# A change to a kernel

A Trainium2 kernel in Tile. Each change is traced through the code before it is run; then its result is given, and at the end why.

## The inputs

From the reference program:

~~~python
D_MODEL = 1024
BATCH = 1
SEQ = 2048
DEPTH = 1
GRID_W = 64
CTX_LEN = 256
N_MIXERS = 2
N_A_LAYERS = (DEPTH + N_MIXERS - 1) // N_MIXERS
N_B_LAYERS = DEPTH // N_MIXERS
EPS = 1e-6
HG_EXPAND = 128
HG_HEADS = D_MODEL // HG_EXPAND
HG_DK = HG_EXPAND
HG_DV = D_MODEL // HG_HEADS
HG_F = HG_HEADS * HG_DK
CHUNK = 64
D_RNN = D_MODEL
LRU_BLOCKS = 4
LRU_BW = D_RNN // LRU_BLOCKS
LRU_CONV_W = 4
LRU_C = 8.0
D_FF = 2816
FFN_CONV_W = 3
kernel_name = "hybrid_hgrn2_rglru_convffn_prefix_dit"
_drawn_inputs = setup_inputs
def setup_inputs(seed: int = 0) -> dict:
    key = jax.random.key(seed)
    ks = iter(jax.random.split(key, 32))
    nrm = lambda shape, s: jax.random.normal(next(ks), shape, jnp.float32) * s
    D = D_MODEL
    a0 = jax.random.uniform(next(ks), (N_B_LAYERS, 2, D_RNN), jnp.float32, 0.9, 0.999)
    sig = a0 ** (1.0 / LRU_C)
    lam = jnp.log(sig) - jnp.log1p(-sig)
    return {
        "x": nrm((BATCH, SEQ, D), 1.0),
        "c": nrm((BATCH, D), 1.0),
        "ctx": nrm((BATCH, CTX_LEN, D), 1.0),
        "c_ctx": nrm((D,), 1.0),
        "w_ada": nrm((DEPTH, D, 6 * D), D ** -0.5),
        "b_ada": nrm((DEPTH, 6 * D), 0.02),
        "norm_g": 1.0 + nrm((DEPTH, 2, D), 0.02),
        "hg_w_in": nrm((N_A_LAYERS, D, 5 * D), D ** -0.5),
        "hg_lb_logits": nrm((N_A_LAYERS + 1, 2, HG_F), 0.1),
        "hg_gnorm": 1.0 + nrm((N_A_LAYERS, HG_DV), 0.02),
        "hg_w_out": nrm((N_A_LAYERS, D, D), D ** -0.5),
        "lru_w_in": nrm((N_B_LAYERS, D, 2 * D_RNN), D ** -0.5),
        "lru_conv_w": nrm((N_B_LAYERS, LRU_CONV_W, D_RNN), LRU_CONV_W ** -0.5),
        "lru_conv_b": nrm((N_B_LAYERS, D_RNN), 0.02),
        "lru_wa": nrm((N_B_LAYERS, 2, LRU_BLOCKS, LRU_BW, LRU_BW), LRU_BW ** -0.5),
        "lru_ba": nrm((N_B_LAYERS, 2, D_RNN), 0.02),
        "lru_wx": nrm((N_B_LAYERS, 2, LRU_BLOCKS, LRU_BW, LRU_BW), LRU_BW ** -0.5),
        "lru_bx": nrm((N_B_LAYERS, 2, D_RNN), 0.02),
        "lru_lambda": lam,
        "lru_w_out": nrm((N_B_LAYERS, D_RNN, D), D_RNN ** -0.5),
        "ffn_w_up": nrm((DEPTH, D, 2 * D_FF), D ** -0.5),
        "ffn_conv_w": nrm((DEPTH, FFN_CONV_W, 2 * D_FF), FFN_CONV_W ** -0.5),
        "ffn_conv_b": nrm((DEPTH, 2 * D_FF), 0.02),
        "ffn_w_down": nrm((DEPTH, D_FF, D), D_FF ** -0.5),
        "final_g": 1.0 + nrm((D,), 0.02),
    }
def setup_inputs(seed=0):
    import zlib
    import numpy as np
    out = dict(_drawn_inputs(seed))
    spreads = {}
    factors = {'ctx': 8.0,
     'c_ctx': 6.804,
     'norm_g': 3.368,
     'hg_lb_logits': 8.0,
     'hg_gnorm': 4.748,
     'ffn_conv_b': 5.261,
     'final_g': 2.82}
    for name, (base, spread) in spreads.items():
        noise = np.random.default_rng([zlib.crc32(name.encode()), seed]).standard_normal(out[name].shape)
        drawn = base * np.exp(spread * noise) if base else spread * noise
        out[name] = __import__('jax').numpy.asarray(drawn.astype(out[name].dtype))
    for name, factor in factors.items():
        out[name] = (out[name] * factor).astype(out[name].dtype)
    return out
~~~

## The kernel

This version passes the check below. Parts that the changes do not touch are left out, as marked.

~~~python
import heapq
import numpy as np
from contextlib import ExitStack
import concourse.bass as bass
import concourse.tile as tile
import concourse.bacc as bacc
from concourse import mybir
from concourse.bass_utils import run_bass_kernel_spmd
F32 = mybir.dt.float32
F32R = mybir.dt.float32r
BF16 = mybir.dt.bfloat16
U32 = mybir.dt.uint32
AF = mybir.ActivationFunctionType
OP = mybir.AluOpType
AX = mybir.AxisListType
PSUM = bass.MemoryType.PSUM
DRAM = bass.MemoryType.DRAM
D = 1024
T = 2048
TC = 256
NH = 8
KT = 8
NT = T // 128
# ... lines 24 to 27 left out
HT = NT // 2
# ... lines 29 to 32 left out
UT = 4
NS = 4 * UT
SEG = 33
def body(ctx, tc, a, out):
    nc = tc.nc
    pe, act, dve, pool, sp = nc.tensor, nc.scalar, nc.vector, nc.gpsimd, nc.sync
    cst = ctx.enter_context(tc.tile_pool(name="cst", bufs=1))
    dr = ctx.enter_context(tc.tile_pool(name="dr", bufs=1, space=DRAM))
    m_rows = [dr.tile([1, D], F32, name=f"m_row{i}") for i in range(4)]
    stash = [dr.tile([128, 2, NH, 2, 128], F32, name=f"stash{i}") for i in range(NT)]
    lat_d = [dr.tile([128, D], F32, name=f"lat{i}") for i in range(NT)]
    vec = cst.tile([128, V_N], F32, name="vec")
    sp.dma_start(vec, a["vecs"])
# ... lines 46 to 53 left out
    def rms_scale(dst, ss, n, width):
        dve.tensor_scalar(dst, ss, 1.0 / width, EPS, OP.mult, OP.add)
        pool.tensor_tensor(dst, dst, mhalf[:, 0:n], OP.pow)
    def split(h, l, src):
        act.activation(h, src, AF.Copy)
        dve.tensor_tensor(l, src, h.bitcast(F32), OP.subtract)
# ... lines 60 to 64 left out
    decb = small("decb", (128, NH, NT))
    def pool_(stack, name, bufs=1, **kw):
        return stack.enter_context(tc.tile_pool(name=name, bufs=bufs, reuse_waits="tile", **kw))
    def is_late(h, t):
        return h == NH - 1 and t == NT - 1
    def normalize(xt, junk, stp, on_act=False):
        ss = stp.tile([128, 1], F32, name="ss", tag="ss", bufs=2)
        rs = stp.tile([128, 1], F32, name="rs", tag="rs", bufs=2)
        act.activation(junk, xt, AF.Square, accum_out=ss)
        rms_scale(rs, ss, 1, D)
        if on_act:
            act.activation(xt, xt, AF.Copy, scale=rs)
        else:
            dve.tensor_scalar(xt, xt, rs, None, OP.mult)
    def transpose_mod(xt, hm, g, psp, A, B, tag, bufs, on_act):
# ... lines 80 to 83 left out
        for j in range(4):
            k = g * 4 + j
            if on_act:
                act.activation(hm[:, k, :], tp[:, j, :], AF.Identity, bias=B[:, k:k + 1],
                               scale=A[:, k:k + 1])
            else:
                dve.tensor_scalar(hm[:, k, :], tp[:, j, :], A[:, k:k + 1], B[:, k:k + 1],
                                  OP.mult, OP.add)
    ch = ctx.enter_context(ExitStack())
    rawp = pool_(ch, "rawp", 2)
    hp = pool_(ch, "hp")
    Sf = hp.tile([128, NH, 128], F32, name="Sf", tag="Sf", bufs=1)
    Sb = hp.tile([128, NH, 128], F32, name="Sb", tag="Sb", bufs=1)
    late = Sf[:, 0:4]
    c1 = ctx.enter_context(ExitStack())
    wp = pool_(c1, "wp", 4)
    hq = pool_(c1, "hq")
    fix = pool_(c1, "fix")
    gp = pool_(c1, "gp", 2)
    xp = pool_(c1, "xp")
    def place(i, shape, dt, name):
        return hp.tile(shape, dt, name=name, tag=f"place{i}", bufs=1)
# ... lines 106 to 112 stand in the diff
        return tok[u, kh]
    def put_tok(hm, t, kh):
        src = hm[:, 4 * kh:4 * kh + 4]
        j = t % UT
        if t < 0:
            b = cxt[:, kh, t + 2]
            split(b[:, 0], b[:, 1], src)
        elif t < HT:
            b = block(t // UT, kh)[:, j]
            split(b[:, 0], b[:, 1], src)
        else:
            b = xp.tile([128, 2, 4, 128], F32R, name="stg", tag="stg", bufs=1)
            split(b[:, 0], b[:, 1], src)
            sp.dma_start(tok_d[t // UT - 2][kh][:, j], b.bitcast(F32))
    def x_tile(xt, t):
        src, r = (a["x"], t) if t >= 0 else (a["ctx"], t + 2)
        sp.dma_start(xt, src[r * 128:(r + 1) * 128])
    def load_w(h, ty):
        raw = rawp.tile([128, D], F32, name="raw", tag="raw")
        sp.dma_start(raw, a["w_in"][h, ty])
        w = wp.tile([128, 2, KT, 128], F32R, name="w", tag="w")
        split(w[:, 0], w[:, 1], raw.rearrange("p (k n) -> p k n", k=KT))
        return w
    def load_x(xt, t):
        x_tile(xt, t)
        junk = xp.tile([128, D], F32, name="junk", tag="stg", bufs=1)
        normalize(xt, junk, gp, on_act=True)
    HEAD0 = (2, 1, 3, 0)
    staged = {}
    with ExitStack() as c0:
# ... lines 143 to 146 left out
        mps = [p0s.tile([2, 512], F32, name=f"mps{n}") for n in range(4)]
        ada = [place(i, [128, 4, D], F32, "wada") for i in range(4)]
        def early_x(t):
            tag = ("ke", "ke", "kd", "qp", "qp", "qi", "qi")[t + 2]
            staged[t] = gp.tile([128, D], F32, name="x0", tag=tag, bufs=1 if tag == "kd" else 2)
            load_x(staged[t], t)
        for k in range(KT):
            for i in range(2):
                n = 2 * k + i
                wt = ada[n // 4][:, n % 4]
                (sp if i else act).dma_start(
                    wt, a["w_ada"][k * 128:(k + 1) * 128, i * D:(i + 1) * D])
                for n in range(2):
                    pe.matmul(mps[2 * i + n], silv[:, k, :], wt[:, n * 512:(n + 1) * 512],
                              start=k == 0, stop=k == KT - 1)
# ... lines 162 to 174 stand in the diff
            dve.tensor_tensor(A1[i], mt[:, 8:16, i], vec[:, V_BA + 8:V_BA + 16], OP.add)
            dve.scalar_tensor_tensor(A1[i], A1[i], 1.0, vec[:, V_NG:V_NG + 8], OP.add, OP.mult)
        hms = [xp.tile([128, KT, 128], F32, name="hm", tag="hm", bufs=1),
               xp.tile([128, KT, 128], F32, name="hm", tag="xt", bufs=1),
               gp.tile([128, KT, 128], F32, name="hm", tag="S", bufs=1)]
        for g in range(2):
            for j, hm in enumerate(hms):
                t = j - 2
                m = 0 if t >= 0 else 1
                transpose_mod(staged[t], hm, g, p0s, A1[m], B1[m], "tr", 3, (g + j) % 2)
                put_tok(hm, t, g)
        with tc.issue_after(ada_done.ins):
            head0.update({ty: load_w(0, ty) for ty in HEAD0[2:]})
        for t in range(1, 5):
            early_x(t)
        l0, l1 = vec[:, V_LB:V_LB + 16], vec[:, V_LB + 16:V_LB + 32]
        lbw = gp.tile([128, 2, 128], F32, name="lbw", tag="so", bufs=2)
        mx, eb = lbw[:, 0, 0:16], lbw[:, 0, 16:48]
        e2 = lbw[:, 1, 0:32].rearrange("p (a b) -> p a b", a=2)
        pool.memset(eb, float(np.e))
        dve.tensor_tensor(mx, l0, l1, OP.max)
        dve.tensor_tensor(e2[:, 0], l0, mx, OP.subtract)
        dve.tensor_tensor(e2[:, 1], l1, mx, OP.subtract)
        e2f = e2.rearrange("p a b -> p (a b)")
        pool.tensor_tensor(e2f, eb, e2f, OP.pow)
        dve.tensor_tensor(mx, e2[:, 0], e2[:, 1], OP.add)
        dve.reciprocal(mx, mx)
        dve.tensor_tensor(lb, e2[:, 0], mx, OP.mult)
        dve.tensor_tensor(oml, e2[:, 1], mx, OP.mult)
    def gate_row(g, i, bias_col, p=rawp):
        sp.dma_start(g, m_rows[i].to_broadcast([128, D]))
        b = p.tile([128, D], F32, name="raw", tag="raw")
        sp.dma_start(b, a["b_ada"][:, bias_col:bias_col + D].to_broadcast([128, D]))
        dve.tensor_tensor(g, g, b, OP.add)
    wos = {}
    def w_out_part(v, k):
        i = 2 * (k // 4) + (v == "l")
        if i not in wos:
            wos[i] = place(i, [128, 4, D], F32R, "wo")
        return wos[i][:, k % 4]
    def mixer_scan():
        ps = pool_(c1, "ps", space=PSUM)
# ... lines 217 to 221 left out
                               compare_op=OP.is_ge, fill=0.0, base=blk - 1, channel_multiplier=-1)
        mf, mb = [fix.tile([128, 1, 128], F32, name=n) for n in ("mf", "mb")]
        for m, s in ((mf, 1), (mb, -1)):
            pool.memset(m, 1.0)
            q = m[:, 0].rearrange("p (a b) -> p a b", b=32)
            in_block(m[:, 0].rearrange("p (a c) -> p a c", a=2), 64)
            pool.affine_select(out=q, in_=q, pattern=[[32 * s, 4], [s, 32]],
# ... lines 229 to 254 stand in the diff
            heapq.heappush(agenda, (when, len(asked), f))
            asked.append(when)
        asked = []
        def run(until):
            while agenda and agenda[0][0] <= until:
                heapq.heappop(agenda)[2]()
        def tick():
            clock[0] += 1
            run(clock[0])
        def acc(z, w, rs):
            for k in range(KT):
# ... lines 266 to 269 left out
                pe.matmul(z, w[:, 1, k], h, start=False, stop=k == KT - 1, skip_group_check=True)
                tick()
        def project(w, u):
            n = 2 if u is None else UT
            z = ps.tile([128, n, 128], F32, name="z", tag="pj", bufs=3)
            acc(z, w, [cxt[:, kh] if u is None else tok[u, kh] for kh in range(2)])
            return z
        def make_tok(t, xt=None):
            got = [xt]
            hms = []
            def load():
                got[0] = xp.tile([128, D], F32, name="xt", tag="xt", bufs=1)
                load_x(got[0], t)
            def put(g):
                if g == 0:
                    hms.append(xp.tile([128, KT, 128], F32, name="hm", tag="hm", bufs=1))
                transpose_mod(got[0], hms[0], g, ps, A1[0], B1[0], "tr", 1, g)
# ... lines 287 to 289 left out
        def gates(d, h, u, z):
# ... lines 291 to 294 left out
            j = (1 - d) * NH + h
            act.activation(F, F, AF.Identity, bias=lb[:, j:j + 1], scale=oml[:, j:j + 1])
        def swish(z, tag):
            x = gp.tile([128, UT, 128], F32, name=tag, tag=tag, bufs=2)
# ... lines 299 to 301 left out
        def factors(h, u, t0, q):
            nt = 2 if u is None else UT
            ns = 4 * nt
            F = Fs[1 if u is None else u][:, :, 0:ns]
            S = gp.tile([128, 2, NS, SEG], F32, name="S", tag="S", bufs=1)[:, :, 0:ns]
# ... lines 307 to 310 left out
            def mid(name, shape=(2, NS, 32), bufs=2):
                return gp.tile([128, *shape], F32, name=name, tag=name, bufs=bufs)
            ke = mid("ke")[:, :, 0:ns]
            dve.tensor_tensor(ke[:, 0], S[:, 0, :, 0:32], S[:, 0, :, 1:SEG], OP.subtract)
            dve.tensor_tensor(ke[:, 1, :, 31::-1], S[:, 1, :, 0:32], S[:, 1, :, 1:SEG],
# ... lines 316 to 318 left out
            sd = mid("sd", (2, UT))[:, :, 0:nt]
# ... lines 320 to 323 left out
            pool.tensor_tensor(sd, pre[:, :, :, 3], tot[:, :, :, 3], OP.mult)
# ... lines 325 to 328 left out
            def scaled(dst, src, w):
                w = w[..., None].to_broadcast(list(w.shape) + [32])
                dve.tensor_tensor(dst, src, w, OP.mult)
            if u is None:
                kd = mid("kd", bufs=1)[:, :, 0:ns]
                scaled(kd, ke, TBf[:, 0:4:3])
                return kd, sd
            pool.tensor_copy(decb[:, h, t0:t0 + nt], sd[:, 0])
# ... lines 337 to 343 left out
            rt = mid("rt", (2, NS))
            dve.reciprocal(rt, S[:, :, :, 32])
            qp = mid("qp")
            qv = q.rearrange("p j (c t) -> p (j c) t", t=32)
            dve.tensor_tensor(qp[:, 0], qv, F[:, 0, :, 1:SEG], OP.mult)
            dve.tensor_tensor(qp[:, 1], qv, F[:, 1, :, 32:0:-1], OP.mult)
            def seg(x):
# ... lines 351 to 357 stand in the diff
            scaled(km[:, :, 2:4], seg(ke[:, 0])[:, :, 2:4], TX[:, 1, :, 2:4])
            def halves(x, first):
                c = x[:, 0, first]
                step, inner = (32, [1, 32]) if len(x.shape) > 3 else (1, [0, 32])
                return bass.AP(tensor=c.tensor, offset=c.offset,
                               ap=[list(c.ap[0]), [(NS + 1 - 2 * first) * step, 2],
                                   [2 * step, NS // 2], inner])
            dve.tensor_tensor(halves(qp, 1), halves(qp, 1), halves(rt, 1), OP.mult)
            kd = mid("kd", bufs=1)
            scaled(kd, ke, TBf[:, 0:4:3])
            dve.tensor_tensor(halves(ke, 0), halves(ke, 0), halves(rt, 0), OP.mult)
            return kd, sd, ke, qp, qi, qm, km
        def turned(kd, s0, n):
            tr = ps.tile([128, n, 2, 128], F32, name="tr", tag="tr")
            for i in range(n):
                for d in range(2):
                    pe.transpose(tr[:, i, d], kd[:, d, 4 * (s0 + i):4 * (s0 + i) + 4], ident)
            kt = gp.tile([128, 2, 2, 128], F32, name="kt", tag="kt", bufs=2)
            act.activation(kt[:, 0:n], tr, AF.Copy)
            return kt
        def values(z, n):
            vt = gp.tile([128, UT, 128], F32, name="vt", tag="vt", bufs=1)
            act.activation(vt[:, 0:n], z, AF.Copy)
            v = gp.tile([128, UT, 128], F32, name="v", tag="v", bufs=2)
            def turn():
                tr = ps.tile([128, n, 128], F32, name="tr", tag="tr")
                for i in range(n):
                    pe.transpose(tr[:, i], vt[:, i], ident)
                act.activation(v[:, 0:n], tr, AF.Copy)
            return v, turn
        def context_state(h, kd, sd, v):
            kt = turned(kd, 0, 2)
            kv = ps.tile([128, 2, 2, 128], F32, name="kv", tag="kv")
            for s in range(2):
                for d in range(2):
                    pe.matmul(kv[:, d, s], kt[:, s, d], v[:, s], start=True, stop=True)
            kb = gp.tile([128, 2, 128], F32, name="kb", tag="sk", bufs=2)
            act.activation(kb, kv[:, 0], AF.Copy)
            dve.tensor_copy(Sf[:, h], kv[:, 1, 0])
            dve.scalar_tensor_tensor(Sf[:, h], Sf[:, h], sd[:, 1, 1:2], kv[:, 1, 1],
                                     OP.mult, OP.add)
            dve.scalar_tensor_tensor(Sb[:, h], kb[:, 1], sd[:, 0, 0:1], kb[:, 0],
# ... lines 400 to 468 stand in the diff
                    pool.tensor_copy(late[:, 1], g[:, i])
                else:
                    sp.dma_start(stash[t0 + i][:, 1, h, 1], g[:, i])
        ones = small("ones", (128, 1))
        pool.memset(ones, 1.0)
        def ada_rest():
            for i in range(4):
                acc_ = xp.tile([128, D], F32, name="acc", tag="xt", bufs=1)
                c = (2 + i) * D
                for k in range(KT):
                    raw = rawp.tile([128, D], F32, name="raw", tag="raw")
                    sp.dma_start(raw, a["w_ada"][k * 128:(k + 1) * 128, c:c + D])
                    if k == 0:
                        dve.tensor_scalar(acc_, raw, sil[:, k:k + 1], None, OP.mult)
                    else:
                        dve.scalar_tensor_tensor(acc_, raw, sil[:, k:k + 1], acc_, OP.mult, OP.add)
                    if k < KT - 1:
                        yield
                row = rawp.tile([1, D], F32, name="row", tag="raw")
                for n in range(2):
                    z = ps.tile([1, 512], F32, name="z", tag="pj", bufs=3)
                    pe.matmul(z, ones, acc_[:, n * 512:(n + 1) * 512], start=True, stop=True)
                    act.activation(row[:, n * 512:(n + 1) * 512], z, AF.Copy)
                sp.dma_start(m_rows[i], row)
                yield
        g1s = []
        def gate1():
# ... lines 496 to 506 stand in the diff
            def weight(ty):
                if ty not in w:
                    w[ty] = load_w(h, ty)
                return w[ty]
            t0 = [HT * g, HT * g + UT]
            first = g == h == 0
            made, vs, qs = {}, {}, {}
            if g == 0:
                for d in range(2):
                    gates(d, h, None, project(weight(2 - d), None))
                ckd, csd = factors(h, None, None, None)
                cv, turn = values(project(weight(3), None), 2)
                at(clock[0] + 2, turn)
                at(clock[0] + 6, lambda: context_state(h, ckd, csd, cv))
            def gate(u):
                for d in range(2):
# ... lines 523 to 561 stand in the diff
                at(2 + 4 * (t - 1) + 2 * i, f)
        for t in range(5, 8):
            for i, f in enumerate(make_tok(t)):
                at(20 + 10 * (t - 5) + 3 * i, f)
        for g in range(2):
            for h in range(NH):
                if g == 0 and 2 <= h < 6:
                    for n in range(2):
                        for i, f in enumerate(make_tok(HT + 2 * (h - 2) + n)):
                            at(clock[0] + 8 + 44 * n + 8 * i, f)
                if g == 1 and h == 0:
                    for u in range(2):
                        for kh in range(2):
                            del tok[u, kh]
                            sp.dma_start(block(u, kh).bitcast(F32), tok_d[u][kh])
                if g == 1 and h < NH - 1:
# ... lines 578 to 588 stand in the diff
    sh2, sc2 = small("sh2"), small("sc2")
    def mrow_T(i):
        return m_rows[i].rearrange("o (k p) -> p (o k)", p=128)
    sp.dma_start(sh2, mrow_T(1))
    sp.dma_start(sc2, mrow_T(2))
    dve.tensor_tensor(B2, sh2, vec[:, V_BA + 24:V_BA + 32], OP.add)
    dve.tensor_tensor(A2, sc2, vec[:, V_BA + 32:V_BA + 40], OP.add)
    dve.scalar_tensor_tensor(A2, A2, 1.0, vec[:, V_NG + 8:V_NG + 16], OP.add, OP.mult)
# ... lines 597 to 619 left out
    def split_w(p, src, tag, bufs):
        w = p.tile([128, 2, 4, 128], F32R, name="w", tag=tag, bufs=bufs)
        split(w[:, 0], w[:, 1], src)
# ... lines 623 to 626 left out
    ogs2 = qp.tile([128, 2, NH, 2, 128], F32, name="og", tag="og", bufs=1)
    ghl2 = qp.tile([128, 2, 2, KT, 128], F32R, name="ghl", tag="ghl", bufs=1)
    kqs2 = qp.tile([128, 2, NH, 2, 128], F32, name="kq", tag="kq", bufs=1)
    raws = {}
    def raw_up(b):
        if not raws:
            raws["tile"] = qp.tile([128, 4, 2, 4, 128], F32, name="raw", tag="og", bufs=1)
# ... lines 634 to 636 left out
        sp.dma_start(r.rearrange("p i k n -> p (i k n)"), a["w_up"][b])
# ... lines 638 to 644 left out
    def load_rhs(half, n):
        if half == 0 or n not in EARLY:
            rhs[n] = rhs_tile(n)
            sp.dma_start(rhs[n].bitcast(F32), rhs_d[half][n])
    class Pair:
        def __init__(self, half, c):
            self.half, self.c, self.w = half, c, {}
        def load(self):
            self.raw = [raw_up(b) for b in (self.c, NFF + self.c)]
            self.src = {"A11": self.raw[0][:, 0], "A12": self.raw[0][:, 1]}
        def sums(self, eng, s1, s2):
            (a11, a12), (a21, a22) = [[r[:, i] for i in range(2)] for r in self.raw]
            eng.tensor_tensor(s1, a21, a22, OP.add)
            eng.tensor_tensor(s2, s1, a11, OP.subtract)
            self.src = {"A11": a11, "A12": a12, "A21": a21, "A22": a22, "S1": s1, "S2": s2}
        def sums_in_place(self):
# ... lines 661 to 663 left out
            act.activation(v["A11"], v["S1"], AF.Copy)
            self.src = {"S3": v["A21"], "S4": v["A12"], "S1": v["A11"], "A22": v["A22"]}
        def split(self, n, w=None):
            if n in self.w:
                return
            if n == "S3" and n not in self.src:
                s3 = self.src["A21"]
                pool.tensor_tensor(s3, self.src["A11"], s3, OP.subtract)
                self.src[n] = s3
            if n == "S4" and n not in self.src:
                s2 = self.src["S2"]
                pool.tensor_tensor(s2, self.src["A12"], s2, OP.subtract)
                self.src[n] = s2
            if w is None:
                w = wp.tile([128, 2, 4, 128], F32R, name="w", tag="w", bufs=RING)
            split(w[:, 0], w[:, 1], self.src[n])
            self.w[n] = w
    begun, behind = [], []
    first = [Pair(1, q) for q in range(2)]
    def mixer_out(c3):
        wn = pool_(c3, "wn", 2)
        wk = pool_(c3, "wk", 2)
        ps = pool_(c3, "ps2", 2, space=PSUM)
        def load_stash(i, t):
            ko = (kqs2, ogs2)[i][:, t % 2]
            n = NH
            if is_late(NH - 1, t):
                n = NH - 1
                act.activation(ko[:, n], late[:, 2 - 2 * i:4 - 2 * i], AF.Copy)
            sp.dma_start(ko[:, 0:n], stash[t][:, i, 0:n])
            return ko
        kqs, gts = {}, {}
        def heads(t, between=()):
            if t:
                kqs[t - 1] = load_stash(0, t - 1)
            kq, og = kqs.pop(t), gts.pop(t)
            between = list(between)
            ss = wk.tile([128, NH], F32, name="ss8", tag="ss8")
            rs = wk.tile([128, NH], F32, name="rs8", tag="rs8")
            q4s = [slice(q4 * 4, (q4 + 1) * 4) for q4 in range(2)]
            ois = []
            for hs in q4s:
                oi = ps.tile([128, 4, 128], F32, name="oi", tag="oi")
# ... lines 707 to 709 left out
                ois.append(oi)
            for hs, oi in zip(q4s, ois):
                o = og[:, hs, 0]
                dve.tensor_tensor(o, o, oi, OP.add)
                if between:
                    between.pop(0)()
                act.activation(oi, o, AF.Square)
            for h in range(NH):
                dve.scalar_tensor_tensor(Sb[:, h], Sb[:, h], decb[:, h, t:t + 1],
                                         kq[:, h, 0], OP.mult, OP.add)
            for hs, oi in zip(q4s, ois):
                dve.tensor_reduce(ss[:, hs], oi, AX.X, OP.add)
            if between:
                between.pop(0)()
            rms_scale(rs, ss, NH, 128)
            o = og[:, 0:4, 0]
            dve.tensor_tensor(o, o, rs[:, 0:4, None].to_broadcast([128, 4, 128]), OP.mult)
            for h in range(4, NH):
                act.activation(og[:, h, 0], og[:, h, 0], AF.Copy, scale=rs[:, h:h + 1])
            return og
        def heads_T(t, og):
            gh, gl = [ghl2[:, t % 2, i] for i in range(2)]
            for q4 in range(2):
                hs = slice(q4 * 4, (q4 + 1) * 4)
                tp = ps.tile([128, 4, 128], F32, name="tp", tag="tr", bufs=4)
                for j in range(4):
                    pe.transpose(tp[:, j], og[:, q4 * 4 + j, 0], ident)
                g = og[:, hs, 1]
                dve.tensor_tensor(g, tp, g, OP.mult)
                split(gh[:, hs], gl[:, hs], g)
            return gh, gl
        def residual(n, lat, gh, gl):
            cs = slice(n * 512, (n + 1) * 512)
            y = ps.tile([128, 512], F32, name="y", tag="y")
            for k in range(KT):
                pe.matmul(y, gh[:, k], w_out_part("h", k)[:, cs], start=k == 0, stop=False)
                pe.matmul(y, gh[:, k], w_out_part("l", k)[:, cs], start=False, stop=False)
                pe.matmul(y, gl[:, k], w_out_part("h", k)[:, cs], start=False, stop=k == KT - 1)
            dve.tensor_tensor(lat[:, cs], lat[:, cs], y, OP.add)
        def norm_steps(lat, xn):
# ... lines 750 to 752 left out
            return (lambda: rms_scale(rs, ss, 1, D),
# ... lines 754 to 756 left out
        def put(n, t, src):
            half, j = t // HT, t % HT // 2
            if half == 1 and n in EARLY:
                split(rhs[n][:, j, 0], rhs[n][:, j, 1], src)
                return
            if t:
                w = split_w(rawp, src, "raw", 2)
                (sp if t > 1 else act).dma_start(rhs_d[half][n][:, j], w.bitcast(F32))
                return
            w = last_put.pop(0)
            split(w[:, 0], w[:, 1], src)
            act.dma_start(rhs_d[half][n][:, j], w.bitcast(F32))
        def norm2(t, xn, on_act=True):
            hm = wn.tile([128, KT, 128], F32, name="hm", tag="hm", bufs=3)
            for g in range(2):
                transpose_mod(xn, hm, g, ps, A2, B2, "tr", 4, on_act)
            a, b = hm[:, 0:4], hm[:, 4:8]
            if t % 2:
# ... lines 775 to 778 left out
                odd.append(hm)
                return
            hm1 = odd.pop()
# ... lines 782 to 790 left out
        kqs[NT - 1] = load_stash(0, NT - 1)
        gts[NT - 1] = load_stash(1, NT - 1)
        og = heads(NT - 1)
        gts[NT - 2] = load_stash(1, NT - 2)
        gs = [heads_T(NT - 1, og)]
        ogs = [heads(NT - 2)]
        gts[NT - 3] = load_stash(1, NT - 3)
        sp.dma_start(conv[:, 0:V_CN], a["conv"])
        prev = None
        def load_lat(t):
            lat = wn.tile([128, D], F32, name="lat", tag="lat")
            sp.dma_start(lat, a["x"][t * 128:(t + 1) * 128])
            return lat
        next_lat = load_lat(NT - 1)
        for t in range(NT - 1, -1, -1):
            lat = next_lat
            steps = ()
# ... lines 808 to 813 stand in the diff
                for f in steps:
                    f()
            if t:
# ... lines 817 to 823 stand in the diff
            if t == 1:
                load_rhs(1, "T2")
                for p in first:
                    p.load()
            if t == 0:
                for q, p in enumerate(first):
                    p.split("A11", hp.tile([128, 2, 4, 128], F32R, name="w", tag=("Sf", "Sb")[q],
# ... lines 831 to 837 left out
            sp.dma_start(lat_d[t], lat)
            prev = lat
        xn = wn.tile([128, D], F32, name="xn", tag="xn", bufs=1)
# ... lines 841 to 845 left out
        for q, p in enumerate(first):
            p.split("A12", pl[0][:, q])
        for q, p in enumerate(first):
            p.sums(dve, *[pl[1][:, q, i].bitcast(F32) for i in range(2)])
        for q, p in enumerate(first):
            p.split("S2", pl[0][:, 2 + q])
        al = []
        for q, p in enumerate(first):
            z = ps.tile([128, HJ, 128], F32, name="z", tag="y")
            acc_mm(z, p.w.pop("A11"), rhs["B11"], True)
            u2 = h2p.tile([128, HJ, 128], F32, name="u2", tag="u2", bufs=2)
            act.activation(u2, z, AF.Copy)
            al.append((z, u2))
        for q, p in enumerate(first):
            z, u2 = al[q]
            acc_mm(z, p.w.pop("A12"), rhs["B21"], False)
            ug = u_tile(h2p, "g")
            act.activation(cols(ug, 0), z, AF.Copy)
            begun.append((u2, ug))
            if q == 0:
                behind.append(tc.cur_priority)
                norm2(0, xn)
        for q, p in enumerate(first):
            u2, _ = begun[q]
            z = ps.tile([128, HJ, 128], F32, name="z", tag="oi")
            acc_mm(z, p.w.pop("S2"), rhs["T2"], True)
            dve.tensor_tensor(u2, u2, z, OP.add)
# ... lines 873 to 877 left out
    fa, fr, fp = [ctx.enter_context(ExitStack()) for _ in range(3)]
    rp = pool_(fr, "rp", side="right")
    wk = pool_(fa, "wka", 2)
    ps = pool_(fp, "psa", 2, space=PSUM)
# ... lines 882 to 884 left out
    class Middle:
# ... lines 886 to 898 left out
        def tap(self, i, k):
# ... lines 900 to 907 left out
            else:
                r = self.r[i][:, n]
                dve.scalar_tensor_tensor(r, x, cw, r, OP.mult, OP.add)
                if i == 0 and k == 2:
                    act.activation(r, r, AF.Silu)
        def out(self):
# ... lines 914 to 920 left out
            sp.dma_start(m1[:, j0:j0 + HJ], vt[:, 1])
            if self.p.half:
                sp.dma_start(m0[:, j0, 1:], v[:, 1:128])
                sp.dma_start(m0[:, j0 + 1:j0 + HJ], vt[:, 0, 1:])
            else:
                sp.dma_start(m0[:, 0:HJ], vt[:, 0])
                sp.dma_start(m0[:, HJ, 0:1], v[:, HALF:HALF + 1])
# ... lines 928 to 933 left out
    for half in (1, 0):
        for s in range(NFF // 2):
            pairs = [Pair(half, 2 * s + q) for q in range(2)]
            order = RIGHT
            if half == 1 and s == 0:
                pairs = first
                order = ("T1", "B22", "T3", "T4")
            todo += [(half, s, n, q, pairs) for n in order for q in range(2)]
    lefts, rights = {}, {}
    def b_block(i, j, c, raw):
        r = (i * NC + c) * 128
        sp.dma_start(raw, a["w_down"][r:r + 128, j * 512:(j + 1) * 512])
        return raw
    def a_block(i, k, c, raw):
        sp.dma_start(raw, m_d[i][k][:, c].rearrange("p j n -> p (j n)"))
        return raw
    def right_split(s, src):
        w = wp.tile([128, 2, 512], F32R, name="wd", tag="w", bufs=RING)
        split(w[:, 0], w[:, 1], src)
# ... lines 953 to 961 left out
    def down_begin(i):
# ... lines 963 to 966 left out
        if i == 6:
            for c in range(2):
                first_raw.append(a_block(0, 0, c, raw_down()))
# ... lines 970 to 975 left out
        if 12 <= i:
            split(*lefts[i - 12], first_raw[i - 8])
# ... lines 978 to 981 left out
    for q, (u2, ug) in enumerate(begun):
        u2s[q], ugs[q] = u2, ug
    def prepare(g):
        if g >= len(todo):
            return
        half, s, n, q, pairs = todo[g]
        for p in pairs[:q + 1]:
            if id(p) not in loaded:
                loaded.add(id(p))
                p.load()
                p.sums(pool, *[wk.tile([128, 4, 128], F32, name=n, tag=n) for n in ("s1", "s2")])
        pairs[q].split(LEFT[n])
# ... lines 994 to 997 left out
    with tc.high_priority(offset=tc.cur_priority - behind[0]):
# ... lines 999 to 1002 left out
    for g, (half, s, n, q, pairs) in enumerate(todo):
        prepare(g + LOOK)
        if pending:
            pending.pop(0)()
        w, r = pairs[q].w.pop(LEFT[n]), rhs[n]
        if n == "B11":
            z = bank["a", q] = ps.tile([128, HJ, 128], F32, name="za", tag="za")
            acc_mm(z, w, r, True)
            u2s[q] = h2p.tile([128, HJ, 128], F32, name="u2", tag="u2", bufs=2)
            act.activation(u2s[q], z, AF.Copy)
        elif n == "T2":
            z = ps.tile([128, HJ, 128], F32, name="zb", tag="zb")
            acc_mm(z, w, r, True)
            dve.tensor_tensor(u2s[q], u2s[q], z, OP.add)
        elif n == "T1":
            z = bank["d", q] = ps.tile([128, HJ, 128], F32, name="zd", tag="zd")
# ... lines 1019 to 1049 left out
    ps = pool_(fb, "psb", 8, space=PSUM)
# ... lines 1051 to 1061 left out
    st = {}
# ... lines 1063 to 1094 left out
    def load_right(s):
# ... lines 1096 to 1101 left out
        raw = []
# ... lines 1103 to 1138 left out
    def finish(t, vs):
        ss = wk.tile([128, 1], F32, name="ssf", tag="ssf", bufs=2)
        rs = wk.tile([128, 1], F32, name="rsf", tag="rsf", bufs=2)
        dve.tensor_tensor(ss, sums[:, 0, t:t + 1], sums[:, 1, t:t + 1], OP.add)
        rms_scale(rs, ss, 1, D)
        for i, v in enumerate(vs):
            cs = slice(i * 512, (i + 1) * 512)
            dve.scalar_tensor_tensor(v, v, rs, st["fg"][:, cs], OP.mult, OP.mult)
            sp.dma_start(out[t * 128:(t + 1) * 128, cs], v)
# ... lines 1148 to 1194 left out
    S = V = None
    for s in range(N):
        ph, c = divmod(s, NC)
        if s == 4:
# ... lines 1199 to 1202 left out
            S = wk.tile([128, NC, HT, 128], F32, name="S")
# ... lines 1204 to 1217 left out
        for _ in range(4):
# ... lines 1219 to 1272 left out
~~~

## The check

Each version is built for the chip and then run in the instruction-level simulator with its race detector on. The run must end, and the outputs must be finite and agree with the reference within bounds. A version can fail by a data race, a semaphore race, a deadlock, NaN or inf, wrong values, a read of memory that it has not written, or a refusal by the build. The simulator fills memory that was never written with NaN and refuses most reads of bytes that still belong to an earlier tile. Tile gives a tile its slot at its first write; tiles of one tag take their slots in the order in which the code first writes them, while other ready work may be reordered; a deadlock over slots is found when the kernel is built.

## Change 1, to the kernel above

~~~diff
--- before.py
+++ after.py
@@ -106,7 +106,7 @@
     TOK = [128, UT, 2, 4, 128]
     tok = {}
     tok_d = [[dr.tile(TOK, F32, name=f"tok{u}{kh}") for kh in range(2)] for u in range(2)]
-    cxt = hq.tile([128, 2, 2, 2, 4, 128], F32R, name="cxt")
+    cxt = hq.tile([128, 2, 2, 2, 4, 128], F32R, name="cxt", tag="cxt", bufs=1)
     def block(u, kh):
         if (u, kh) not in tok:
             tok[u, kh] = place(2 * u + kh, TOK, F32R, "tok")
@@ -162,13 +162,12 @@
             if 3 <= k < 6:
                 early_x(k - 5)
         head0 = {ty: load_w(0, ty) for ty in HEAD0[:2]}
-        m2 = [rawp.tile([2, 2, 512], F32, name="m2", tag="raw") for _ in range(2)]
+        m2 = [gp.tile([2, 512], F32, name="m2", tag="qg"[n // 2], bufs=2) for n in range(4)]
         for n in range(4):
-            ada_done = act.activation(m2[n // 2][:, n % 2], mps[n], AF.Copy)
-        m2f = [m.rearrange("p a b -> p (a b)") for m in m2]
+            ada_done = act.activation(m2[n], mps[n], AF.Copy)
         mt = p0s.tile([128, 16, 2], F32, name="mt")
         for j in range(16):
-            pe.transpose(mt[:, j, :], m2f[j // 8][:, j % 8 * 128:(j % 8 + 1) * 128],
+            pe.transpose(mt[:, j, :], m2[j // 4][:, j % 4 * 128:(j % 4 + 1) * 128],
                          ident[0:2, 0:2])
         for i in (1, 0):
             dve.tensor_tensor(B1[i], mt[:, 0:8, i], vec[:, V_BA:V_BA + 8], OP.add)
@@ -229,26 +228,23 @@
                                compare_op=OP.is_ge, fill=0.0, base=0, channel_multiplier=-s)
         for i in range(2):
             pool.memset(mb[64 * i:64 * i + 64, 0, 64 - 64 * i:128 - 64 * i], 1.0)
-        mfu, mbu = [m.bitcast(U32).to_broadcast([128, 2, 128]) for m in (mf, mb)]
-        scs = [ps.tile([128, 2, 2, 128], F32, name=f"sc{i}", tag=f"sc{i}", bufs=1)
-               for i in range(2)]
+        masks = [m.bitcast(U32).to_broadcast([128, UT, 128]) for m in (mb, mf)]
+        scs = [ps.tile([128, UT, 128], F32, name=f"sc{d}", tag=f"sc{d}", bufs=1)
+               for d in range(2)]
         for sc in scs:
             dve.memset(sc, 0.0)
         d1 = fix.tile([128, NS, SEG], BF16, name="d1")
         pool.memset(d1, 0.0)
         pool.memset(d1[:, :, 0:1], 1.0)
         Fs = [fix.tile([128, 2, NS, SEG], F32, name=f"F{i}") for i in range(2)]
-        ABs = [[fix.tile([128, 2, 128], F32, name=f"AB{i}{d}") for d in range(2)]
-               for i in range(2)]
+        ABs = [fix.tile([128, UT, 128], F32, name=f"AB{d}") for d in range(2)]
         TBs = [fix.tile([128, 4, UT, 4], F32, name=f"TB{i}") for i in range(2)]
         TXs = [fix.tile([128, 2, UT, 4], F32, name=f"TX{i}") for i in range(2)]
         for i in range(2):
             pool.memset(Fs[i], 1.0)
             pool.memset(TBs[i], 1.0)
             pool.memset(TXs[i], 1.0)
-            for d in range(2):
-                pool.memset(ABs[i][d], 0.0)
-        count = {"A": 0}
+            pool.memset(ABs[i], 0.0)
         clock = [0]
         agenda = []
         def at(when, f):
@@ -351,7 +347,7 @@
                 return x.rearrange("p (s g) t -> p s g t", g=4)
             qi = mid("qi")
             scaled(qi, qp, TBf[:, 1:3])
-            qm, km = [mid(n, (UT, 4, 32)) for n in ("qm", "km")]
+            qm, km = [mid(n, (UT, 4, 32), bufs=1) for n in ("qm", "km")]
             scaled(qm[:, :, 0:2], seg(qp[:, 0])[:, :, 0:2], TX[:, 0, :, 0:2])
             scaled(qm[:, :, 2:4], seg(qp[:, 1])[:, :, 2:4], TX[:, 0, :, 2:4])
             scaled(km[:, :, 0:2], seg(ke[:, 1])[:, :, 0:2], TX[:, 1, :, 0:2])
@@ -400,69 +396,75 @@
                                      OP.mult, OP.add)
         def unit_steps(h, t0, made):
             kd, sd, ke, qp, qi, qm, km = made
-            kts, ats = {}, {}
-            def scores(p):
-                kts[p] = turned(kd, 2 * p, 2)
-                n = count["A"] % 2
-                count["A"] += 1
-                sc = scs[n]
-                def score(i, d, k, kc, q, qc):
-                    pe.matmul(sc[32 * kc:32 * kc + 32, i, d, 32 * qc.start:32 * qc.stop], k, q,
+            kts, states, vs = [], [], []
+            at_ = gp.tile([128, UT, 128], F32, name="at", tag="at", bufs=2)
+            q_ = act if h == NH - 1 and t0 == NT - UT else sp
+            def scores():
+                def score(d, s, k, kc, q, qc):
+                    pe.matmul(scs[d][32 * kc:32 * kc + 32, s, 32 * qc.start:32 * qc.stop], k, q,
                               start=True, stop=True, skip_group_check=True)
-                for i in range(2):
-                    s = 2 * p + i
+                kts.append(turned(kd, 0, 2))
+                for s in range(UT):
                     for j in range(4):
                         qc = slice(2 - j // 2 * 2, 4 - j // 2 * 2)
-                        score(i, 0, km[:, s, j], j, qm[:, s, qc], qc)
+                        score(0, s, km[:, s, j], j, qm[:, s, qc], qc)
                     for d in range(2):
                         for j in range(4):
                             qc = slice(j // 2 * 2, j // 2 * 2 + 2) if j % 2 == 1 - d \
                                 else slice(j, j + 1)
-                            score(i, d, ke[:, d, 4 * s + j], j,
+                            score(d, s, ke[:, d, 4 * s + j], j,
                                   qp[:, d, 4 * s + qc.start:4 * s + qc.stop], qc)
-                at_ = gp.tile([128, 2, 128], F32, name="at", tag="at", bufs=2)
-                af, ab = ABs[n]
-                dve.copy_predicated(af, mbu, sc[:, :, 0])
-                dve.copy_predicated(ab, mfu, sc[:, :, 1])
-                dve.tensor_tensor(at_, af, ab, OP.add)
-                ats[p] = at_
-            def outputs(p, v):
-                kt, at_ = kts[p], ats[p]
+                kts.append(turned(kd, 2, 2))
+                for d in range(2):
+                    dve.copy_predicated(ABs[d], masks[d], scs[d])
+                dve.tensor_tensor(at_, *ABs, OP.add)
+            def stepped(p):
+                if p == 0:
+                    states.append(gp.tile([128, UT - 1, 128], F32, name="states", tag="states",
+                                          bufs=1))
+                kt, v = kts[p], vs[0]
+                st = [Sf[:, h]] + [states[0][:, i] for i in range(UT - 1)] + [Sf[:, h]]
                 kv = ps.tile([128, 2, 2, 128], F32, name="kv", tag="kv")
-                o = ps.tile([128, 2, 128], F32, name="o", tag="o")
-                s0 = 2 * p
                 for d in (1, 0):
                     for i in range(2):
-                        pe.matmul(kv[:, d, i], kt[:, i, d], v[:, s0 + i], start=True, stop=True)
+                        pe.matmul(kv[:, d, i], kt[:, i, d], v[:, 2 * p + i], start=True, stop=True)
                 for i in range(2):
-                    s = s0 + i
-                    inner = qi[:, 1, 4 * s:4 * s + 4]
-                    pairs = [(inner, Sf[:, h]), (at_[:, i], v[:, s])]
-                    for n, (l, r) in enumerate(pairs[::-1] if i else pairs):
-                        pe.matmul(o[:, i], l, r, start=n == 0, stop=n == 1)
-                    dve.scalar_tensor_tensor(Sf[:, h], Sf[:, h], sd[:, 1, s:s + 1], kv[:, 1, i],
+                    s = 2 * p + i
+                    dve.scalar_tensor_tensor(st[s + 1], st[s], sd[:, 1, s:s + 1], kv[:, 1, i],
                                              OP.mult, OP.add)
-                so = gp.tile([128, 2, 128], F32, name="so", tag="so", bufs=2)
                 sk = gp.tile([128, 2, 128], F32, name="sk", tag="sk", bufs=2)
-                last = is_late(h, t0 + s0 + 1)
-                n = 1 if last else 2
-                act.activation(so[:, 0:n], o[:, 0:n], AF.Copy)
+                n = 2
+                if is_late(h, t0 + 2 * p + 1):
+                    n = 1
+                    act.activation(late[:, 2], kv[:, 0, 1], AF.Copy)
+                    pool.tensor_copy(late[:, 3],
+                                     qi[:, 0, 4 * UT - 4:].rearrange("p g t -> p (g t)"))
                 act.activation(sk[:, 0:n], kv[:, 0, 0:n], AF.Copy)
-                if last:
-                    act.activation(late[:, 0], o[:, 1], AF.Copy)
-                    act.activation(late[:, 2], kv[:, 0, 1], AF.Copy)
-                    s = s0 + 1
-                    pool.tensor_copy(late[:, 3],
-                                     qi[:, 0, 4 * s:4 * s + 4].rearrange("p g t -> p (g t)"))
-                q_ = act if h == NH - 1 and t0 + s0 > NT - 5 else sp
                 for i in range(n):
-                    s, t = s0 + i, t0 + s0 + i
-                    q_.dma_start(stash[t][:, 1, h, 0], so[:, i])
+                    s, t = 2 * p + i, t0 + 2 * p + i
                     q_.dma_start(stash[t][:, 0, h, 0], sk[:, i])
                     sp.dma_start(stash[t][:, 0, h, 1],
                                  qi[:, 0, 4 * s:4 * s + 4].rearrange("p g t -> p (g t)"))
-            return ([lambda p=p: scores(p) for p in range(2)],
-                    [lambda v, p=p: outputs(p, v) for p in range(2)])
+            def outputs(p):
+                v = vs[0]
+                st = [Sf[:, h]] + [states[0][:, i] for i in range(UT - 1)]
+                o = ps.tile([128, 2, 128], F32, name="o", tag="o")
+                for i in range(2):
+                    s = 2 * p + i
+                    pe.matmul(o[:, i], qi[:, 1, 4 * s:4 * s + 4], st[s], start=True, stop=False)
+                    pe.matmul(o[:, i], at_[:, s], v[:, s], start=False, stop=True)
+                so = gp.tile([128, 2, 128], F32, name="so", tag="so", bufs=2)
+                n = 2
+                if is_late(h, t0 + 2 * p + 1):
+                    n = 1
+                    act.activation(late[:, 0], o[:, 1], AF.Copy)
+                act.activation(so[:, 0:n], o[:, 0:n], AF.Copy)
+                for i in range(n):
+                    q_.dma_start(stash[t0 + 2 * p + i][:, 1, h, 0], so[:, i])
+            def second():
+                outputs(0)
+                stepped(1)
+            return scores, (vs.append, lambda: stepped(0), second, lambda: outputs(1))
         def keep_gate(h, t0, g):
             for i in range(UT):
                 if is_late(h, t0 + i):
@@ -496,11 +498,18 @@
             g1 = xp.tile([128, D], F32, name="g1", tag="xt", bufs=1)
             gate_row(g1, 0, 2 * D)
             g1s.append(g1)
+        wraw = []
         def out_weight(k):
-            raw = rawp.tile([128, D], F32, name="raw", tag="raw")
+            if k < 4:
+                raw = rawp.tile([128, D], F32, name="raw", tag="raw")
+            else:
+                if not wraw:
+                    wraw.append(hq.tile([128, 4, D], F32, name="wraw", tag="cxt", bufs=1))
+                raw = wraw[0][:, k - 4]
             sp.dma_start(raw, a["w_out"][k * 128:(k + 1) * 128, :])
             dve.scalar_tensor_tensor(raw, raw, vec[:, V_GN:V_GN + 1], g1s[0], OP.mult, OP.mult)
-            split(w_out_part("h", k), w_out_part("l", k), raw)
+            if k < 4:
+                split(w_out_part("h", k), w_out_part("l", k), raw)
         rest = ada_rest()
         def head(g, h):
             w = head0 if g == h == 0 else {}
@@ -523,39 +532,43 @@
                     gates(d, h, u, project(weight(2 - d), u))
             def query(u, after):
                 q = swish(project(weight(0), u), "q")
-                made[u] = unit_steps(h, t0[u], factors(h, u, t0[u], q))
-                for f, dt in zip(made[u][0], after):
+                scores, made[u] = unit_steps(h, t0[u], factors(h, u, t0[u], q))
+                at(clock[0] + after, scores)
+            def value(u, after):
+                v, turn = values(project(weight(3), u), UT)
+                made[u][0](v)
+                at(clock[0] + 2, turn)
+                if after:
+                    finish(u, after)
+            def finish(u, after):
+                for f, dt in zip(made[u][1:], after):
                     at(clock[0] + dt, f)
-            def value(u, after):
-                vs[u], turn = values(project(weight(3), u), UT)
-                at(clock[0] + 2, turn)
-                for f, dt in zip(made[u][1], after):
-                    at(clock[0] + dt, lambda f=f, v=vs[u]: f(v))
             def out_gate(u):
                 keep_gate(h, t0[u], swish(project(weight(4), u), "g"))
             if first:
                 gate(0)
-                query(0, (24, 40))
-                vs[0], turn = values(project(weight(3), 0), UT)
-                at(clock[0] + 2, turn)
+                query(0, 24)
+                value(0, ())
                 gate(1)
-                for f, dt in zip(made[0][1], (10, 16)):
-                    at(clock[0] + dt, lambda f=f, v=vs[0]: f(v))
-                query(1, (22, 30))
-                value(1, (26, 32))
+                finish(0, (10, 14, 18))
+                query(1, 18)
+                value(1, (16, 20, 24))
                 out_gate(0)
                 out_gate(1)
                 return
             gate(0)
-            query(0, (20, 28))
+            query(0, 16)
             gate(1)
-            query(1, (22, 28))
-            value(0, (6, 10))
-            out_gate(0)
+            query(1, 14)
+            value(0, (5, 9, 13))
             if g == 1 and h == NH - 1:
+                value(1, (9, 13, 17))
+                out_gate(0)
                 for k in range(4):
                     at(clock[0] + 2 * k, lambda k=k: out_weight(k))
-            value(1, (10, 16))
+            else:
+                out_gate(0)
+                value(1, (5, 9, 13))
             out_gate(1)
         for t in range(1, 5):
             for i, f in enumerate(make_tok(t, staged[t])):
@@ -578,11 +591,13 @@
                     for i in range(5):
                         at(clock[0] + 4 + 16 * i, lambda: next(rest, None))
                 if g == 1 and h == NH - 1:
-                    at(clock[0] + 20, gate1)
+                    at(clock[0] + 4, gate1)
+                    for k in range(4, KT):
+                        at(clock[0] + 4 * k, lambda k=k: out_weight(k))
                 head(g, h)
+        run(1 << 30)
         for k in range(4, KT):
-            out_weight(k)
-        run(1 << 30)
+            split(w_out_part("h", k), w_out_part("l", k), wraw[0][:, k - 4])
     mixer_scan()
     c1.close()
     A2, B2 = small("A2"), small("B2")
@@ -808,6 +823,8 @@
             if prev is not None:
                 xn = wn.tile([128, D], F32, name="xn", tag="xn", bufs=1)
                 steps = norm_steps(prev, xn)
+            if t and t < NT - 1:
+                gs.append(heads_T(t - 1, ogs.pop(0)))
             if t > 1:
                 ogs.append(heads(t - 2, steps))
             else:
@@ -817,7 +834,7 @@
                 next_lat = load_lat(t - 1)
             g = gs.pop(0)
             residual(0, lat, *g)
-            if ogs:
+            if t == NT - 1:
                 gs.append(heads_T(t - 1, ogs.pop(0)))
             if t > 2:
                 gts[t - 3] = load_stash(1, t - 3)
~~~

### Trace

**1. Hunks in order.**
- `cxt` gets `tag="cxt", bufs=1` in `hq`.
- `m2` becomes four `[2, 512]` tiles in `gp`, tags `q` and `g`.
- `masks`, `scs` and `ABs` are now indexed by direction and span `UT`=4 tiles. `count` goes.
- `qm` and `km` drop to one slot.
- `unit_steps` is rebuilt as scores, stepped and outputs, with a new tile `states`.
- `out_weight` for k≥4 uses `wraw` in the tag of `cxt`.
- `head` gets new delays. The `w_out` splits for k≥4 move after `run(1 << 30)`.
- In `mixer_out`, `heads_T(t-1)` moves ahead of `heads(t-2)`.

**2. `m2`.** `"qg"[n // 2]` gives q, q, g, g, two tiles per tag with two slots. Each takes 2 KiB, as does a `[128, UT, 128]` tile of those tags. The transposes read `m2[j // 4][:, j % 4 * 128...]`: j=0 reads columns 0–127 of m2[0], j=7 columns 384–511 of m2[1], j=15 the end of m2[3]. `mps[2*i+n]` carries the same column order. All 512 columns are written by the `AF.Copy` first. The values hold.

**3. Masks and banks.** Formerly `af` took `mbu` with `sc[:, :, 0]`, and `ab` took `mfu` with direction 1. `[... for m in (mb, mf)]` indexed by d keeps that. `scs[d]` is 4·128·4 = 2048 bytes, one bank. The printed PSUM tags are pj 3, sc0, sc1, tr, kv and o, together 8 banks. `ABs` is 2×2 KiB against 4×1 KiB before.

Do the scores overlap within a bank? For d=0, km rows j=0,1 fill blocks 2–3 and j=2,3 fill blocks 0–1. ke rows fill j=0→0, 1→0–1, 2→2, 3→2–3. They are disjoint, and every matmul is start and stop, so clearing the `has_written` bits harms nothing. Blocks never written hold zeros from `dve.memset(sc, 0.0)`. Mask and data shapes are both [128,4,128].

**4. State recurrence.** `st = [Sf, s0, s1, s2, Sf]`.
- `stepped(0)` writes st[1] from Sf, then st[2] from st[1].
- `stepped(1)` writes st[3] from st[2], then Sf from st[3].
- `outputs(0)` reads st[0]=Sf and st[1]; `outputs(1)` reads st[2] and st[3].

Could outputs(0) see the updated Sf? `second` calls `outputs(0)` before `stepped(1)`, so the write to Sf is tracked behind that read. The late tile: t0=12, p=1 gives t=15, n=1, and `qi[:, 0, 4 * UT - 4:]` is groups 12–15, as 4·3 was. `late` aliases heads 0–3 of Sf, whose last use is over by head 7 of g=1.

**5. The `o` bank.** The start of i=1 is now `qi` with a state, which may be ready before `at_` of i=0. If it ran between the two matmuls of i=0, its start would clear the bits and the second would overwrite; the Trainium skill's PSUM page says so and warns that no error is raised. The code emits both matmuls of i=0 first. Tile gives two TensorE instructions on one bank of a tensor queue order, and the skill's TensorE page has matmuls start and complete in program order. Group 0 is therefore finished before the start of group 1.

**6. Clock of a usual head (start C).** gate(0) ends at 16, query(0) at 24, scores0 is at 40, gate(1) ends at 40, query(1) at 48, scores1 is at 62. value(0) ends at 56, with turn 58, stepped0 61, second 65, outputs1 69. out_gate(0) ends at 64. value(1) ends at 72, with turn 74, stepped0 77, second 81, outputs1 85. In g=0 the context adds 24 in front.

`v` is appended when `value` runs, before any step that reads `vs[0]`. `states` (one slot): unit 0 lives 61–69, unit 1 77–85, and the next head begins again at 141 or later. `qm`, `km` and `kd` of unit 1 are emitted at 48, after scores0 at 40. `qi`: the next head's first comes at 104, long after 69.

**7. `kt`, two slots.** scores1 at 62 makes two kts. The first replaces unit 0's kts[0], read at 61. The second replaces kts[1], read by `stepped(1)` only at 65, later in the code. Is that a cycle? The ACT copy into the fourth kt waits for unit 0's kv matmuls. Those need kts[1] (made at 40), v (turned at 58), and the kv slot released by the `stepped(0)` readers. `outputs(0)` needs `at_`, `qi`, the same `v`, `Sf`, `states`, and the `o` and `so` slots. None needs the `tr` bank that the blocked copy holds, nor another kt. The copy is not ready while later work is, so the scheduler can take stepped(1) first. There is delay, with no ring.

**8. First head.** The context takes 24 ticks, context_state is at 30, query(0) ends at 48, scores0 is at 72, value(0) ends at 56 with turn at 58. `finish(0, (10,14,18))` after tick 72 gives 82, 86, 90. query(1) ends at 80, scores1 is at 98, value(1) ends at 88 with 104, 108, 112. Here scores1 follows second(u0), so kts turn over in code order. `value(0, ())` schedules no step, and `finish` supplies exactly three.

**9. Last head and `wraw`.** `wraw` is 16 KiB, as is `cxt`. Once `put_tok` has filled it, `cxt` is read only through the `u is None` projections in g=0, and `wraw` is first written at g=1, h=7, clock +16. `m_rows[0]` comes from `rest`: 7 heads × 5 calls = 35 cover its 32 yields.

value(1) now ends at 64 and out_gate(0) at 72, so out_weight(0..3) run from 73. Their places 0 and 1 held tok[0], whose last projection is out_gate(0). Places 2 and 3 held tok[1] and are written by the splits after `run(1 << 30)`, past out_gate(1). outputs1 of unit 1 (64+17=81) falls in that run. All `wraw` reads precede `c1.close()`.

**10. Space in `gp`.** `at` grows 2 KiB and `states` adds 1.5 KiB, while `qm` and `km` give back 4 KiB. The net is −0.5 KiB.

**11. `mixer_out`.** t=15: the new call is skipped, heads(13) runs, gs pops 15, then heads_T(14). t=14: heads_T(13), heads(12), gs pops 14. A middle trip, t=8: heads_T(7), heads(6), pop 8. t=1: heads_T(0), pop 1. t=0: pop 0.

`ghl2[:, (t-1)%2]` last held tile t+1, whose use belongs to the previous trip; the left-out lines hide the second residual, but accesses to the tile are tracked in code order. `load_stash(1, t-3)` reuses the og half of t−1 after heads_T(t−1) in the code.

**12. Weighing.** No fault is found. The riskiest access is the fourth `kt`, written in code before `stepped(1)` frees its slot; `kt, v = kts[p], vs[0]` closes it, since that reader needs only tiles already complete. The order in the o bank comes second. The forecast is a pass.

Verdict before the run: it passes the check (chance of passing: 85 in 100).

### Result

The version passed the check. It also gave the right result on a Trainium2 chip.

## Why change 1 passed

A near version deadlocked:

~~~text
DeadlockException: Deadlock detected!
Tile wraw_11338 (needed by I-11339, InstDMACopy from kernel.py::509) is waiting for a slot of tag 'cxt' of pool 'hq' (bufs=1); all of that tag's slots are held by cxt_138.
Tile xt_2391 (needed by I-2392, InstDMACopy from kernel.py::129) is waiting for a slot of tag 'xt' (without tag= or offset=, a tile's tag is its name) of pool 'xp' (bufs=1); all of that tag's slots are held by xt_2112.
Tile kt_1716 (needed by I-1717, InstActivation from kernel.py::372) is waiting for a slot of tag 'kt' (without tag= or offset=, a tile's tag is its name) of pool 'gp' (bufs=1); all of that tag's slots are held by kt_1661.
[cut]
~~~

From that version to this one:

~~~diff
--- before.py
+++ after.py
@@ -188,5 +188,5 @@
             early_x(t)
         l0, l1 = vec[:, V_LB:V_LB + 16], vec[:, V_LB + 16:V_LB + 32]
-        lbw = gp.tile([128, 2, 128], F32, name="lbw", tag="so", bufs=1)
+        lbw = gp.tile([128, 2, 128], F32, name="lbw", tag="so", bufs=2)
         mx, eb = lbw[:, 0, 0:16], lbw[:, 0, 16:48]
         e2 = lbw[:, 1, 0:32].rearrange("p (a b) -> p a b", a=2)
@@ -348,5 +348,5 @@
             qi = mid("qi")
             scaled(qi, qp, TBf[:, 1:3])
-            qm, km = [mid(n, (UT, 4, 32)) for n in ("qm", "km")]
+            qm, km = [mid(n, (UT, 4, 32), bufs=1) for n in ("qm", "km")]
             scaled(qm[:, :, 0:2], seg(qp[:, 0])[:, :, 0:2], TX[:, 0, :, 0:2])
             scaled(qm[:, :, 2:4], seg(qp[:, 1])[:, :, 2:4], TX[:, 0, :, 2:4])
@@ -369,5 +369,5 @@
                 for d in range(2):
                     pe.transpose(tr[:, i, d], kd[:, d, 4 * (s0 + i):4 * (s0 + i) + 4], ident)
-            kt = gp.tile([128, 2, 2, 128], F32, name="kt", tag="kt", bufs=1)
+            kt = gp.tile([128, 2, 2, 128], F32, name="kt", tag="kt", bufs=2)
             act.activation(kt[:, 0:n], tr, AF.Copy)
             return kt
@@ -398,5 +398,5 @@
             kd, sd, ke, qp, qi, qm, km = made
             kts, states, vs = [], [], []
-            at_ = gp.tile([128, UT, 128], F32, name="at", tag="at", bufs=1)
+            at_ = gp.tile([128, UT, 128], F32, name="at", tag="at", bufs=2)
             q_ = act if h == NH - 1 and t0 == NT - UT else sp
             def scores():
@@ -454,5 +454,5 @@
                     pe.matmul(o[:, i], qi[:, 1, 4 * s:4 * s + 4], st[s], start=True, stop=False)
                     pe.matmul(o[:, i], at_[:, s], v[:, s], start=False, stop=True)
-                so = gp.tile([128, 2, 128], F32, name="so", tag="so", bufs=1)
+                so = gp.tile([128, 2, 128], F32, name="so", tag="so", bufs=2)
                 n = 2
                 if is_late(h, t0 + 2 * p + 1):
~~~

The weak place is `turned`, called twice inside `scores` with one `tr` slot: the pool `ps` takes the default `bufs=1`. In a usual head, counting from its start in the second pass over the heads, scores of unit 0 run at tick 40, `turn` at 58 and `stepped(0)` at 61. With `bufs=2` both `kt` tiles of that call get a slot, so `tr` is freed before `turn`.

With `bufs=1` a ring forms. The second `kt` copy waits for the first `kt`. That one is freed by `stepped(0)`, whose kv matmuls read `v`. `v` comes from `turn`, which needs the `tr` slot the blocked copy still holds. The message shows `kt_1716` waiting on `kt_1661`; that these are one call's two tiles is likely, since it does not give the head. The waits of `xt_2391` and `wraw_11338` are likely downstream: `make_tok` also needs `tr`, and `cxt` is still to be read.

Two slots also suffice for unit 1. Its scores come at 62 and its second `kt` waits for `stepped(1)` at 65, but that reads a `v` already turned at 58, so no further `tr` is needed. The rule comes from the code's order and from slots being given at first write in that order.

The trace in hindsight. The forecast was right. Step 7 decided it: it asked whether a blocked `kt` copy closes a ring, and checked that no reader needs "the `tr` bank that the blocked copy holds". Step 6 supplied its ticks 58, 61, 62 and 65, which recount correctly. Step 11 rested on left-out lines for the second residual's use of `ghl2`, and said so. The result settles that doubt and the o-bank order of step 5 for this version, in the simulator and in the reported chip run.

To carry over. When a step is merged so that one call fills several tiles of a tag through a single PSUM slot, check that the tag has slots for all of them unless their readers can run without that PSUM slot. Follow the reader's inputs back to see whether one of them is made through it.
